# A change to a kernel

A Trainium2 kernel in Tile. Each change is traced through the code before it is run; then its result is given, and at the end why.

## The inputs

From the reference program:

~~~python
D_MODEL = 1024
BATCH = 1
SEQ = 512
DEPTH = 2
MLA_HEADS = 8
MLA_NOPE_DIM = 128
MLA_ROPE_DIM = 64
MLA_V_DIM = 128
MLA_Q_RANK = 384
MLA_KV_RANK = 256
ROPE_THETA = 10000.0
SWA_Q_HEADS = 16
SWA_KV_HEADS = 4
SWA_HEAD_DIM = 64
WINDOW = 128
REL_BUCKETS = 32
REL_MAX_DIST = 128
D_FF = 4 * D_MODEL
BLOCK = 128
LN_EPS = 1e-5
RMS_EPS = 1e-6
kernel_name = 'yoco_mla_swa_sink_t5_deepnorm'
_drawn_inputs = setup_inputs
def setup_inputs(seed: int = 0) -> dict:
    key = jax.random.key(seed)
    ks = jax.random.split(key, 20)
    n_a = DEPTH // 2
    n_b = DEPTH - n_a
    beta = (8 * DEPTH) ** -0.25
    f32 = jnp.float32
    def nrm(k, shape, fan_in, gain=1.0):
        return jax.random.normal(k, shape, f32) * (gain * fan_in ** -0.5)
    in_w = MLA_Q_RANK + MLA_KV_RANK + MLA_ROPE_DIM
    kv_k = nrm(ks[8], (D_MODEL, 1, SWA_KV_HEADS * SWA_HEAD_DIM), D_MODEL)
    kv_v = nrm(ks[9], (D_MODEL, 1, SWA_KV_HEADS * SWA_HEAD_DIM), D_MODEL, beta)
    return {
        'x': jax.random.normal(ks[0], (BATCH, SEQ, D_MODEL), f32),
        'mla_w_in': nrm(ks[1], (n_a, D_MODEL, in_w), D_MODEL),
        'mla_g_q': 1.0 + 0.05 * jax.random.normal(ks[2], (n_a, MLA_Q_RANK), f32),
        'mla_g_kv': 1.0 + 0.05 * jax.random.normal(ks[3], (n_a, MLA_KV_RANK), f32),
        'mla_w_uq': nrm(ks[4], (n_a, MLA_Q_RANK, MLA_HEADS, MLA_NOPE_DIM + MLA_ROPE_DIM), MLA_Q_RANK),
        'mla_w_uk': nrm(ks[5], (n_a, MLA_KV_RANK, MLA_HEADS, MLA_NOPE_DIM), MLA_KV_RANK),
        'mla_w_uv': nrm(ks[6], (n_a, MLA_KV_RANK, MLA_HEADS, MLA_V_DIM), MLA_KV_RANK, beta),
        'mla_w_o': nrm(ks[7], (n_a, MLA_HEADS * MLA_V_DIM, D_MODEL), MLA_HEADS * MLA_V_DIM, beta),
        'kv_w_shared': jnp.concatenate([kv_k, kv_v], axis=1).reshape(D_MODEL, 2 * SWA_KV_HEADS * SWA_HEAD_DIM),
        'swa_w_q': nrm(ks[10], (n_b, D_MODEL, SWA_Q_HEADS * SWA_HEAD_DIM), D_MODEL),
        'swa_sinks': 0.5 * jax.random.normal(ks[11], (n_b, SWA_Q_HEADS), f32),
        'swa_w_o': nrm(ks[12], (n_b, SWA_Q_HEADS * SWA_HEAD_DIM, D_MODEL), SWA_Q_HEADS * SWA_HEAD_DIM, beta),
        'rel_bias': 0.5 * jax.random.normal(ks[13], (REL_BUCKETS, SWA_Q_HEADS), f32),
        'mlp_w_up': nrm(ks[14], (DEPTH, D_MODEL, D_FF), D_MODEL),
        'mlp_w_down': nrm(ks[15], (DEPTH, D_FF, D_MODEL), D_FF, beta),
        'ln_mix_g': 1.0 + 0.05 * jax.random.normal(ks[16], (DEPTH, D_MODEL), f32),
        'ln_mix_b': 0.02 * jax.random.normal(ks[17], (DEPTH, D_MODEL), f32),
        'ln_mlp_g': 1.0 + 0.05 * jax.random.normal(ks[18], (DEPTH, D_MODEL), f32),
        'ln_mlp_b': 0.02 * jax.random.normal(ks[19], (DEPTH, D_MODEL), f32),
    }
def setup_inputs(seed=0):
    import zlib
    import numpy as np
    out = dict(_drawn_inputs(seed))
    spreads = {}
    factors = {'mla_g_q': 8.0, 'mla_g_kv': 8.0, 'mla_w_uk': 2.722, 'swa_sinks': 22.926, 'rel_bias': 4.223}
    for name, (base, spread) in spreads.items():
        noise = np.random.default_rng([zlib.crc32(name.encode()), seed]).standard_normal(out[name].shape)
        drawn = base * np.exp(spread * noise) if base else spread * noise
        out[name] = __import__('jax').numpy.asarray(drawn.astype(out[name].dtype))
    for name, factor in factors.items():
        out[name] = (out[name] * factor).astype(out[name].dtype)
    return out
~~~

## The kernel

This version passes the check below. Parts that the changes do not touch are left out, as marked.

~~~python
import math
from contextlib import ExitStack
import numpy as np
import concourse.bass as bass
from concourse import mybir
F32 = mybir.dt.float32
F32R = mybir.dt.float32r
AF = mybir.ActivationFunctionType
ALU = mybir.AluOpType
PSUM = bass.MemoryType.PSUM
DRAM = bass.MemoryType.DRAM
P = 128
D = 1024
S = 512
NT = S // P
# ... lines 16 to 20 left out
NFF = 4
# ... lines 22 to 24 left out
MLA_SCALE = (NOPE + ROPE) ** -0.5
SWA_SCALE = SHD ** -0.5
NEG = -3.0e38
LN_EPS, RMS_EPS = 1e-5, 1e-6
BANDW = 384
POOL_O, POOL_SO = (0, 2), (0, 1, 2, 6, 7)
# ... lines 31 to 41 stand in the diff
        xp = top.enter_context(tc.tile_pool(name="xp", bufs=1))
        sp = top.enter_context(tc.tile_pool(name="sp", bufs=1))
# ... lines 44 to 49 stand in the diff
            n_names[0] += 1
            return f"{s}_{n_names[0]}"
        def bank(cols=512, tag="mm", bufs=6):
            return ps.tile([P, cols], F32, tag=tag, bufs=bufs, name=nm(tag), padded_shape=[P, 512])
        def tbank():
            return bank(512, "tr", 2)
        def f32(ap):
            return ap.bitcast(F32)
        def split(dst_h, dst_l, src, engine=None, keep=False):
            high = nc.scalar.activation(dst_h, src, AF.Copy)
            if keep:
                pe(high)
            with behind(state.pop("open", None)):
                low = (engine or nc.vector).tensor_sub(dst_l, src, f32(dst_h))
            if pinned[0] and engine is None:
# ... lines 65 to 71 stand in the diff
            for ins in pair or ():
                both.enter_context(tc.issue_after(ins.ins))
            return both
        def pin(ins):
            if pinned[0]:
                pe(ins)
        def group(dst, pairs, first=True, last=True, **kw):
            for i, (st, mv) in enumerate(pairs):
                pe(nc.tensor.matmul(
                    dst, st, mv, start=first and i == 0, stop=last and i == len(pairs) - 1, **kw
                ))
        def three(sh, sl, mh, ml):
            return [(sh, mh), (sh, ml), (sl, mh)]
        stream, off_ring, later, preloads = [], [], [], []
        fetchers, at_hand, fetched = {}, {}, set()
        def tiles_of_weights(aside=None):
            if aside:
                return aside()
            wh = wp.tile([P, 1024], F32R, tag="wh", bufs=4, name=nm("wh"))
            wl = wp.tile([P, 1024], F32R, tag="wl", bufs=4, name=nm("wl"))
            return wh, wl
        def raw_tile():
            return wp.tile([P, 1024], F32, tag="raw", bufs=2, name=nm("raw"))
        def queue(name, ap, low=nc.vector, after=None):
            index = len(stream)
            def make(pieces=1, between=None):
                cols = ap.shape[-1]
                raw = at_hand.pop(index) if index in at_hand else raw_tile()
                wh, wl = tiles_of_weights()
# ... lines 101 to 110 left out
            def fetch(raw):
                at_hand[index] = raw
                fetched.add(index)
                pe(nc.sync.dma_start(raw[:, : ap.shape[-1]], ap))
# ... lines 115 to 125 left out
        def queue_seven(name, key, chunk):
# ... lines 127 to 130 left out
                        quads[a] = xp.tile([P, 4, 512], F32, tag="xt", bufs=8, name=nm("wq"))
                    elif (key, a) == ("U", "b"):
                        quads[a] = gp.tile([P, 4, 512], F32, tag="gb", bufs=1, name=nm("wq"))
                    else:
                        quads[a] = mlp_pool[0].tile([P, 4, 512], F32, tag="quad" + a, bufs=1, name=nm("wq"))
# ... lines 136 to 177 left out
            def alone(jp, aside=None):
                raw = raw_tile()
                pe(nc.sync.dma_start(raw.rearrange("p (a b) -> p a b", a=2), chunk(1, 0, jp)))
                wh, wl = tiles_of_weights(aside)
# ... lines 182 to 184 left out
            of = {
                1: lambda jp, aside=None: loaded("a", jp, (0, 0), 0, 1, aside=aside),
                5: lambda jp: grown("a", jp, 1, 1),
                6: lambda jp: grown("a", jp, 1, 0),
                4: lambda jp: grown("a", jp),
                2: alone,
                3: lambda jp: loaded("b", jp, (1, 1), 0, 1),
                7: lambda jp: grown("b", jp),
            }
            def add(n, asides=(None, None)):
                for jp, aside in enumerate(asides):
                    make = (lambda jp=jp, aside=aside: of[n](jp, aside)) if aside else (lambda jp=jp: of[n](jp))
                    stream.append((name, make))
                    off_ring.append(aside is not None)
# ... lines 199 to 205 stand in the diff
        for kp in range(4):
            queue("w_kv", io["w_kv"][kp])
        for kp in range(4):
            queue("w_q", io["w_q"][kp])
        queue("w_uv", io["w_uv"][0])
        queue("w_h", io["w_h"][0])
        queue("w_qr", io["w_qr"][0], nc.gpsimd)
        queue("w_qr", io["w_qr"][1][:, 0:512], nc.gpsimd)
        second_head = len(stream)
        for h in range(1, H):
            if h == 4:
                queue("w_uv", io["w_uv"][1])
            queue("w_h", io["w_h"][h], nc.gpsimd, {1: "cq", 2: "q", 3: "qr"}.get(h))
# ... lines 219 to 243 stand in the diff
        first_v = len(stream)
        for half_ in range(2):
            queue("w_v", io["w_v"][half_], after="norm")
        for m in range(8):
            queue("w_sq", io["w_sq"][m], nc.gpsimd if m > 1 else nc.vector)
        first_so = len(stream)
        for c in range(8):
            queue("w_so", io["w_so"][c], nc.gpsimd if c in POOL_SO else nc.vector, "sinks" if c == 3 else None)
        mlp_stream(1)
        ready = {}
        state = {"next": 0, "at": 0, "hold": 0}
# ... lines 255 to 258 left out
        def prepare(n):
            state["hold"] += n
            while state["next"] < state["hold"]:
                prep(state["next"])
                state["next"] += 1
        def weights(name):
# ... lines 265 to 272 left out
            got, wh, wl = ready.pop(i)
# ... lines 274 to 276 left out
            hs = [xp.tile([P, 4, S], F32R, tag="xt", bufs=8, name=nm("xth")) for _ in range(2)]
            ls = [xp.tile([P, 4, S], F32R, tag="xt", bufs=8, name=nm("xtl")) for _ in range(2)]
            return hs, ls
        class Feat:
            def __init__(self):
                self.hs, self.ls = xt_pair()
# ... lines 283 to 286 left out
            def turn(self, t):
                turn_tokens(t, self)
# ... lines 289 to 294 left out
        xraw = [xp.tile([P, 4, S], F32, tag="xt", bufs=8, name=nm("xraw")) for _ in range(2)]
# ... lines 296 to 321 left out
        spare = [xp.tile([P, 2, 1024], F32, tag="xt", bufs=8, name=nm("spare")) for _ in range(2)]
        prep(1, 2, lambda j: load_x(2 + j, 1))
        for kp in range(2, 4):
# ... lines 325 to 332 left out
        ident = cp.tile([P, P], F32, name="ident")
# ... lines 334 to 354 left out
        xs = [None] * NT
        def load_gb(which, l):
            if which == "mix":
                gb = [mlp_pool[0].tile([P, D], F32, tag=tag, bufs=1, name=nm("gb")) for tag in ("a12", "a22")]
            else:
                both = gp.tile([P, 2, D], F32, tag="gb", bufs=1, name=nm("gb"))
                gb = [both[:, 0, :], both[:, 1, :]]
            for to, of in zip(gb, "gb"):
                pe(nc.sync.dma_start(to, io[f"ln_{which}_{of}"][l].partition_broadcast(P)))
            return gb
        def last_tokens(gb):
            mp = mlp_pool[0]
            minus, diag = [mp.tile([P, P], F32, name=nm(name)) for name in ("minus", "diag")]
# ... lines 368 to 388 stand in the diff
            stats[t] = None
            r = rsqrt_of(mv[:, 1:2])
            while t == 0 and later:
# ... lines 392 to 401 stand in the diff
                pt = tbank().rearrange("p (a b) -> p a b", a=4)
                for a in range(4):
                    k = n * 4 + a
                    pe(nc.tensor.transpose(pt[:, a, :], xs[t][:, k * P : (k + 1) * P], ident))
                dst.last = split(dst.hs[n][:, :, tk], dst.ls[n][:, :, tk], pt)
        class Pair:
            def __init__(self, hs, ls):
                self.hs, self.ls = hs, ls
            def h(self, k, cols):
                return self.hs[k // 4][:, k % 4, cols]
            def l(self, k, cols):
                return self.ls[k // 4][:, k % 4, cols]
        class TokMajor:
            def __init__(self, src, evac, name):
                self.src, self.evac, self.name = src, evac, name
                self.w, self.b, self.done = [], {}, set()
            def group(self, b, t, kp, w, cols=slice(0, 512)):
                tk = slice(t * P, (t + 1) * P)
                wh, wl = w
                for kk in range(2):
                    k, c = 2 * kp + kk, slice(kk * 512 + cols.start, kk * 512 + cols.stop)
                    group(b, three(self.src.h(k, tk), self.src.l(k, tk), wh[:, c], wl[:, c]), k == 0, k == 7)
            def part(self, t, kp):
# ... lines 425 to 430 left out
                if kp == 3:
                    self.evac(t, slice(0, 512), self.b[t])
            def finish(self, gb=None, dst=None, early=None, gb_at=None):
                for kp in range(4):
                    for t in range(NT):
                        if (t, kp) not in self.done:
                            self.part(t, kp)
                    if kp == gb_at:
                        gb = gb()
                if gb is not None:
                    ws = [weights(self.name) for _ in range(4)]
# ... lines 442 to 470 stand in the diff
                    bs = [bank() for _ in range(NT)]
                    for kp in range(4):
                        w = weights(self.name)
                        for t in range(NT):
                            self.group(bs[t], t, kp, w)
                    for t in range(NT):
                        self.evac(t, slice(512, D), bs[t])
        def run_steps(units, ahead, scores, turn, mix, fill, per, lag, rest):
            total = sum(f[0] for f in fill)
# ... lines 480 to 501 left out
        def count(t, c):
            n = 256 if t == NT - 1 else 512
            if stats[t] is None:
                stats[t] = sp.tile([P, D // n, 6], F32, tag="bn", bufs=4, name=nm("bn"), padded_shape=[P, 4, 6])
            for i in range(c.start // n, c.stop // n):
                pin(nc.vector.bn_stats(stats[t][:, i, :], xs[t][:, i * n : (i + 1) * n]))
                if i == 0:
                    m2 = stats[t][:, 0, 2:3]
                    pin(nc.vector.tensor_scalar(m2, m2, LN_EPS * D, None, ALU.add))
        def add_scaled(t, c, b):
            pin(nc.vector.scalar_tensor_tensor(xs[t][:, c], xs[t][:, c], ALPHA, b, ALU.mult, ALU.add))
        def add_plain(t, c, b):
            nc.vector.tensor_add(xs[t][:, c], b, xs[t][:, c])
# ... lines 515 to 517 left out
        def add_last(t, c, b):
            add_plain(t, c, b)
            count(t, c)
        def feat_major(src, w, dst, cols=slice(0, S), ks=range(KD)):
# ... lines 522 to 548 left out
            def __init__(self, mp):
                self.mp = mp
            def scratch(self):
                return self.mp.tile([P, 4, 256], F32, tag="uv", bufs=3, name=nm("uv"))
            def sum(self, n, a11, a12, a21, a22):
                if n == 5:
                    self.a = self.scratch()
                    nc.vector.tensor_sub(self.a, a21, a22)
                    return self.a
                if n == 3:
                    nc.vector.tensor_sub(self.a, self.a, a11)
                    self.b = self.scratch()
                    nc.vector.tensor_add(self.b, a12, self.a)
                    return self.b
                if n == 7:
                    nc.vector.tensor_sub(self.b, a11, a21)
                    return self.b
                return {1: a11, 2: a12, 4: a22, 6: self.a if n == 6 else None}[n]
        class XFactors(Factors):
            def __init__(self, mp):
                super().__init__(mp)
                self.tiles = {}
                self.xf = [None] * 2
# ... lines 572 to 575 left out
                    self.tiles[tile] = xp.tile([P, 2, 4, 256], F32R, tag="xt", bufs=8, name=nm(("xth", "xtl")[p]))
                return self.tiles[tile][:, at[1]]
            def turn(self, t):
# ... lines 579 to 584 left out
                    self.xf[half_] = self.mp.tile([P, 2, 4, 256], F32R, tag="fac", bufs=3, name=nm("xf"))
# ... lines 586 to 605 left out
                if t == NT - 1:
                    for i in (1, 0):
                        tk = slice(i * P, (i + 1) * P)
                        if i == 0:
                            with tc.issue_after(self.low[1].ins):
                                nc.vector.tensor_add(self.b[:, :, tk], self.b[:, :, tk], self.a[:, :, tk])
                        state["s4"] = split(self.part(3, 0)[:, :, tk], self.part(3, 1)[:, :, tk], self.b[:, :, tk], keep=True)
                    state["hold"] = len(stream)
            def rest(self):
                a11, _, a21, a22 = [f32(self.xf[i][:, n]) for i in range(2) for n in range(2)]
                with behind(state["last"]):
                    state["s2", 0] = (nc.vector.tensor_sub(self.a, self.a, a11),)
                    state["s2", 1] = split(self.part(6, 0), self.part(6, 1), self.a)
# ... lines 619 to 625 stand in the diff
            def take(t, c, b):
                nc.vector.tensor_sub(xs[t][:, c], xs[t][:, c], b)
            class Block:
                def __init__(self, q):
                    self.q = q
                    self.g = {}
                    self.banks = {}
                    self.down = Factors(mp)
                    self.fac = {}
                def bank(self, key, i):
                    if (key, i) not in self.banks:
                        self.banks[key, i] = tbank() if key == ("U", 6) else bank()
                    return self.banks[key, i]
# ... lines 639 to 642 left out
                def up(self, n):
# ... lines 644 to 647 left out
                    key = {3: 3}.get(n) or own_bank[n]
                    for j in range(4):
                        b = self.bank(("U", key), j // 2)
                        wh, wl = w[j // 2]
# ... lines 652 to 663 left out
                def up_out(self, n, i):
                    pairs = slice(2 * i, 2 * i + 2)
                    of = lambda key: self.banks[("U", key), i].rearrange("p (a b) -> p a b", a=2)
                    done = None
                    first = state.get("first") if self.q == 0 and n in (7, 4) else None
# ... lines 669 to 677 left out
                    elif n == 6:
# ... lines 679 to 681 left out
                        nc.vector.tensor_sub(self.v[:, pairs], of(5), self.u[:, pairs])
                        done = "a11"
                        nc.vector.tensor_add(self.quarter(done)[:, pairs], of(3), self.v[:, pairs])
                    elif n == 7:
                        done = "a21"
                        nc.vector.tensor_sub(self.quarter(done)[:, pairs], self.v[:, pairs], of(7))
                    elif n == 4:
                        done = "a22"
                        with behind(first if i == 1 else None):
                            nc.vector.tensor_add(self.quarter(done)[:, pairs], of(7), self.u[:, pairs])
                    if done and i == 1:
# ... lines 693 to 742 stand in the diff
                        nc.vector.tensor_copy(u2[t], b)
                    elif n in (1, 6):
                        nc.vector.tensor_add(u2[t], b, u2[t])
                    elif n == 2:
                        add(t, lows, b)
                    elif n == 5:
                        add(2 + t, highs, b)
                    elif n == 3:
                        add(t, highs, b)
                    elif n == 7:
# ... lines 753 to 803 stand in the diff
            const = mp.tile([P, C_ALL], F32, name="const")
            with tc.issue_after(small.ins):
                nc.sync.dma_start(const, io["const"])
            cmask = const[:, C_MASK : C_MASK + 512]
            causal = mp.tile([P, P], F32, name="causal")
            cos = const[:, C_COS : C_COS + 256].rearrange("p (t d) -> p t d", t=NT)
# ... lines 810 to 816 left out
            cq.append(mp.tile([P, 2, S], F32R, name="cq2"))
            qrot = [xtok.tile([P, 2, 512], F32, tag="x", bufs=NT, name=nm("qrot")) for _ in range(2)]
            def load_x_tokens():
                for t in range(NT):
                    xs[t] = xtok.tile([P, D], F32, tag="x", bufs=NT, name=nm("x"))
# ... lines 822 to 925 left out
                v_h.append(xp.tile([P, NT, S], F32R, tag="xt", bufs=8, name=nm("vh")))
                v_l.append(xp.tile([P, NT, S], F32R, tag="xt", bufs=8, name=nm("vl")))
# ... lines 928 to 990 left out
            oh = [xp.tile([P, 4, S], F32R, tag="xt", bufs=8, name=nm("oh")) for _ in range(2)]
            ol = [xp.tile([P, 4, S], F32R, tag="xt", bufs=8, name=nm("ol")) for _ in range(2)]
# ... lines 993 to 1067 left out
            def values_first():
                w1.append(weights("w_uv"))
                values_in()
            fill = []
            for h in range(2, H):
                if h == 4:
                    fill.append((0, 99, -9, values_first))
                    for t in range(NT):
                        fill.append((1.3, 17, -9, lambda t=t: values(w1[0], t)))
                fill.append((1.3, 4 * h - AHEAD_S - 1, -9, lambda h=h: head_keys(h)))
# ... lines 1078 to 1083 stand in the diff
                for kp in range(3):
                    fill.append((1.3, 99, max(8 * kp + 10, 29 * t), lambda t=t, kp=kp: proj.part(t, kp)))
                    if t == kp == 0:
                        fill.append((0, 99, 17, preloads[0]))
            head_keys(1)
            pair_rotary(0)
            state["hold"] = hold
            head_queries(1)
            run_steps([(h, i) for h in range(H) for i in range(NT)], AHEAD_S, scores, turn, mix, fill, NT, 2,
                      [lambda kp=kp: proj.part(2, kp) for kp in range(2)])
# ... lines 1094 to 1096 left out
                fetchers[i + j](room[:, j, :])
        fetch_two(first_o + 6, gp.tile([P, 2, 1024], F32, tag="gb", bufs=1, name=nm("raw2")))
        gb = lambda: load_gb("mix", 0)
        x2 = Feat()
        with tc.tile_pool(name="mlp0", bufs=1) as mp:
            mlp_pool[0] = mp
# ... lines 1103 to 1109 stand in the diff
            kll = [mp.tile([P, S], F32R, name=nm("skl")) for _ in range(SKVH)]
            def keys(m, cols, b):
                sides = [(2 * m + a, own, to) for a, own in enumerate((lo, hi)) for to in (lo, hi)]
                for j, own, to in sides:
                    nc.scalar.activation(khh[j][to, cols], b[own, :], AF.Copy)
                for j, own, to in sides:
                    nc.vector.tensor_sub(kll[j][to, cols], b[own, :], f32(khh[j][own, cols]))
            vv, dv = [mp.tile([P, NT - 1, SKVH, P], F32R, name=nm("vv")) for _ in range(2)]
# ... lines 1118 to 1120 left out
            def values(t, half_):
# ... lines 1122 to 1125 left out
                tk = slice(t * P, (t + 1) * P)
                for k in range(4 * half_, 4 * half_ + 4):
                    wh, wl = wv[half_]
# ... lines 1129 to 1149 left out
            oh = [xp.tile([P, 4, S], F32R, tag="xt", bufs=8, name=nm("oh")) for _ in range(2)]
            ol = [xp.tile([P, 4, S], F32R, tag="xt", bufs=8, name=nm("ol")) for _ in range(2)]
# ... lines 1152 to 1223 left out
            def turn(h, _):
                m, a = h // 2, h % 2
                p = ps_of[h]
                if a == 0:
                    whole = mp.tile([P, 2, NT, 2, P], F32R, tag="pt", bufs=2, name=nm("pt"))
                    if m % 2:
                        part = mp.tile([P, 2, NT - 1, 2, P], F32R, tag="pm", bufs=1, name=nm("pm"))
                    else:
                        part = gp.tile([P, 2, NT, 2, P], F32R, tag="gb", bufs=1, name=nm("pm"))[:, :, 1:]
                    pts[m] = whole, part
                whole, part = [z[:, :, :, a, :] for z in pts[m]]
                pt = tbank().rearrange("p (a b) -> p a b", a=NT)
                for n in range(NT):
                    pe(nc.tensor.transpose(pt[:, n, :], p[:, n, :], ident))
                split(whole[:, 0], whole[:, 1], pt)
                own = tri[:, None, None, :].broadcast_to([P, 2, NT - 1, P])
                with behind((muls[h + 1],) if h + 1 < SQH else None):
                    nc.gpsimd.tensor_mul(part, f32(whole[:, :, 1:]), own)
# ... lines 1242 to 1292 left out
            for t, kp, u in ((0, 0, 11), (0, 1, 12), (1, 0, 14), (1, 1, 14), (2, 0, 14), (2, 1, 14), (0, 2, 15), (1, 2, 16), (2, 2, 16)):
# ... lines 1294 to 1297 left out
                if (t, kp) == (1, 0):
                    fill.append((0, 13, 13, lambda: fetch_two(
                        first_so + 6, xp.tile([P, 2, 1024], F32, tag="xt", bufs=8, name=nm("raw2"))
# ... lines 1301 to 1303 left out
            begin(
                x2, ["w_k"] * 2, [lambda cols, b, m=m: keys(m, cols, b) for m in range(2)],
# ... lines 1306 to 1308 left out
                for part in range(2):
                    queries(m, part)
            run_steps([(h, 0) for h in range(SQH)], AHEAD_B, scores, turn, mix, fill, 2, 2, [])
        gb = lambda: load_gb("mix", 1)
        with tc.tile_pool(name="mlp1", bufs=1) as mp:
            mlp_pool[0] = mp
# ... lines 1315 to 1321 stand in the diff
    c[:, C_MASK + 384 : C_MASK + 512] = np.where(i[None, :] <= i[:, None], 0.0, NEG).astype(np.float32)
    half = ROPE // 2
    inv = np.float32(10000.0) ** (-np.arange(half, dtype=np.float32) / np.float32(half))
    ang = np.arange(S, dtype=np.float32)[:, None] * inv.astype(np.float32)[None, :]
    co, si = np.cos(ang.astype(np.float64)), np.sin(ang.astype(np.float64))
# ... lines 1327 to 1369 left out
    up, down = a["mlp_w_up"], a["mlp_w_down"]
# ... lines 1371 to 1403 left out
    arrays, io = {}, {}
# ... lines 1405 to 1407 left out
        io[name] = nc.dram_tensor(f"in_{name}", v.shape, F32, kind="ExternalInput").ap()
# ... lines 1409 to 1413 left out
~~~

## The check

Each version is built for the chip and then run in the instruction-level simulator with its race detector on. The run must end, and the outputs must be finite and agree with the reference within bounds. A version can fail by a data race, a semaphore race, a deadlock, NaN or inf, wrong values, a read of memory that it has not written, or a refusal by the build. The simulator fills memory that was never written with NaN and refuses most reads of bytes that still belong to an earlier tile. Tile gives a tile its slot at its first write; tiles of one tag take their slots in the order in which the code first writes them, while other ready work may be reordered; a deadlock over slots is found when the kernel is built.

## Change 1, to the kernel above

~~~diff
--- before.py
+++ after.py
@@ -31,11 +31,11 @@
 WARM = 9
 ON_POOL = ("w_h", "w_o", "w_sq", "w_so")
 STEPS = "U'1 D5 U'2 D3 U'5 D6 D7 U'3 D4 U'6 U'7 U'4 D'1 D'2"
-FIRST_STEPS, LAST_STEPS = "U'1 U'2 U'5 U'3 U'6 U'7 U'4 D'1 D'2", "D5 D3 D6 D7 D4"
+FIRST_STEPS, LAST_STEPS = "U'1 U'2 U'5 U'3 U'6 U'7 U'4 D'1 D'2", "U'1 D5 U'2 D3 U'5 D6 D7 U'3 D4 U'6 U'7 U'4"
 AHEAD_S, AHEAD_B = 3, 2
 C_MASK, C_COS, C_SIN = 0, 512, 768
 C_ALL = 1024
-def build(tc, nc, io, out):
+def build(tc, core, io, out):
     with ExitStack() as top:
         cp = top.enter_context(tc.tile_pool(name="cp", bufs=1))
         wp = top.enter_context(tc.tile_pool(name="wp", bufs=1))
@@ -44,6 +44,20 @@
         xtok = top.enter_context(tc.tile_pool(name="xtok", bufs=1))
         ps = top.enter_context(tc.tile_pool(name="ps", bufs=1, space=PSUM))
         dr = top.enter_context(tc.tile_pool(name="dr", bufs=1, space=DRAM))
+        in_order = [False]
+        class Ordered:
+            def __init__(self, engine):
+                self.engine = engine
+            def __getattr__(self, name):
+                f = getattr(self.engine, name)
+                if not in_order[0]:
+                    return f
+                return lambda *args, **kw: tc.keep_in_program_order(f(*args, **kw))
+        class Engines:
+            vector, scalar, gpsimd = Ordered(core.vector), Ordered(core.scalar), Ordered(core.gpsimd)
+            def __getattr__(self, name):
+                return getattr(core, name)
+        nc = Engines()
         n_names = [0]
         lo, hi = slice(0, 64), slice(64, 128)
         def nm(s):
@@ -65,7 +79,8 @@
                 pe(low)
             return high, low
         def pe(ins):
-            tc.keep_in_program_order(ins)
+            if not (in_order[0] and ins.ins.engine in (mybir.EngineType.DVE, mybir.EngineType.Activation, mybir.EngineType.Pool)):
+                tc.keep_in_program_order(ins)
         pinned = [False]
         def behind(pair):
             both = ExitStack()
@@ -199,7 +214,7 @@
             add.preload = preload
             return add
         def steps_of():
-            rows = [(-1, FIRST_STEPS)] + [(q, STEPS) for q in range(NFF - 1)] + [(NFF - 1, LAST_STEPS)]
+            rows = [(-1, FIRST_STEPS)] + [(q, STEPS) for q in range(NFF - 2)] + [(NFF - 2, LAST_STEPS)]
             for q, row in rows:
                 for x in row.split():
                     yield x[0], q + ("'" in x), int(x[-1])
@@ -219,25 +234,26 @@
         first_o = len(stream)
         for c in range(8):
             queue("w_o", io["w_o"][c], nc.gpsimd if c in POOL_O else nc.vector, "q" if c in POOL_O else "ex" if c == 3 else None)
-        holds = []
+        holds, ends = [], []
+        def down(l, q):
+            return lambda r, c, jp: io["down"][l, q * 8 + 4 * c + 2 * (1 - r) + jp].rearrange(
+                "p (a b) -> p a b", a=2
+            )
         def mlp_stream(l):
             holds.append(len(stream) + 2)
             def up(q):
                 return lambda r, c, jp: io["up"][
                     l, q * 8 + 4 * c + 2 * jp : q * 8 + 4 * c + 2 * jp + 2, :, r * 512 : (r + 1) * 512
                 ].rearrange("c p x -> p c x")
-            def down(q):
-                return lambda r, c, jp: io["down"][l, q * 8 + 4 * c + 2 * (1 - r) + jp].rearrange(
-                    "p (a b) -> p a b", a=2
-                )
             add = {("U", q): queue_seven("up", "U", up(q)) for q in range(NFF)}
-            add |= {("D", q): queue_seven("down", "D", down(q)) for q in range(NFF)}
+            add |= {("D", q): queue_seven("down", "D", down(l, q)) for q in range(NFF - 1)}
             preloads.append(add["U", 0].preload)
             for i, (which, q, n) in enumerate(steps_of()):
                 if i < 2:
                     add[which, q](n, [lambda j=2 * i + jp: aside_of(j) for jp in range(2)])
                 else:
                     add[which, q](n)
+            ends.append(len(stream))
         mlp_stream(0)
         for m in range(2):
             queue("w_k", io["w_k"][m])
@@ -368,21 +384,26 @@
             nc.gpsimd.tensor_scalar(minus, ident, -1.0, None, ALU.mult)
             xg = mp.tile([P, 512], F32, name=nm("xg"))
             nc.gpsimd.tensor_mul(xg, xs[NT - 1][:, 512:D], gb[0][:, 512:D])
-            return minus, diag, xg, bank()
+            return minus, diag, xg, [bank(256) for _ in range(2)]
         def last_norm(gb, minus, diag, xg, b):
             x = xs[NT - 1]
-            pe(nc.tensor.matmul(b, ident, xg, start=True, stop=False))
+            for i in range(2):
+                pe(nc.tensor.matmul(b[i], ident, xg[:, i * 256 : (i + 1) * 256], start=True, stop=False))
             mv = sp.tile([P, 2], F32, tag="mv", bufs=4, name=nm("mv"))
             nc.vector.bn_aggr(mv, stats[NT - 1])
             r = rsqrt_of(mv[:, 1:2])
             nc.scalar.activation(diag, minus, AF.Copy, scale=mv[:, 0:1])
-            pe(nc.tensor.matmul(b, diag, gb[0][:, 512:D], start=False, stop=True))
-            late = slice(0, 512)
-            nc.vector.scalar_tensor_tensor(x[:, late], x[:, late], mv[:, 0:1], gb[0][:, late], ALU.subtract, ALU.mult)
-            for c, src in ((late, x[:, late]), (slice(512, 768), b[:, 0:256]), (slice(768, D), b[:, 256:512])):
-                pin(nc.vector.scalar_tensor_tensor(x[:, c], src, r, gb[1][:, c], ALU.mult, ALU.add))
+            lows, early, late = slice(0, 512), slice(512, 768), slice(768, D)
+            for c, to in zip((early, late), b):
+                pe(nc.tensor.matmul(to, diag, gb[0][:, c], start=False, stop=True))
+            nc.vector.scalar_tensor_tensor(x[:, lows], x[:, lows], mv[:, 0:1], gb[0][:, lows], ALU.subtract, ALU.mult)
+            nc.scalar.activation(x[:, early], b[0], AF.Copy, scale=r)
+            nc.gpsimd.tensor_add(x[:, early], x[:, early], gb[1][:, early])
+            for c, src in ((lows, x[:, lows]), (late, b[1])):
+                nc.vector.scalar_tensor_tensor(x[:, c], src, r, gb[1][:, c], ALU.mult, ALU.add)
                 nc.sync.dma_start(out[(NT - 1) * P : NT * P, c], x[:, c])
-        def layer_norm(t, gb, dst):
+            nc.scalar.dma_start(out[(NT - 1) * P : NT * P, early], x[:, early])
+        def layer_norm(t, gb, dst=None, last=False):
             x = xs[t]
             mv = sp.tile([P, 2], F32, tag="mv", bufs=4, name=nm("mv"))
             pin(nc.vector.bn_aggr(mv, stats[t]))
@@ -392,10 +413,14 @@
                 with behind((state["rs"],)):
                     later.pop(0)()
             pin(nc.vector.scalar_tensor_tensor(x, x, mv[:, 0:1], gb[0], ALU.subtract, ALU.mult))
+            if last:
+                nc.scalar.activation(x, x, AF.Copy, scale=r)
+                nc.gpsimd.tensor_add(x, x, gb[1])
+                if dst is None:
+                    pe(nc.sync.dma_start(out[t * P : (t + 1) * P, :], x))
+                return
             state["norm"] = nc.vector.scalar_tensor_tensor(x, x, r, gb[1], ALU.mult, ALU.add)
             pin(state["norm"])
-            if dst is None:
-                nc.sync.dma_start(out[t * P : (t + 1) * P, :], x)
         def turn_tokens(t, dst):
             tk = slice(t * P, (t + 1) * P)
             for n in range(2):
@@ -442,29 +467,17 @@
                     if callable(gb):
                         gb = gb()
                     for t in range(NT):
-                        end = dst is None and t == NT - 1
-                        n = 2 if end else 1
-                        if end:
-                            parts = last_tokens(gb)
-                        for i in range(n):
-                            c = slice(i * 512 // n, (i + 1) * 512 // n)
-                            b = bank(512 // n)
-                            for kp in range(4):
-                                self.group(b, t, kp, ws[kp], c)
-                            pinned[0] = early
-                            with tc.high_priority():
-                                self.evac(t, slice(512 + c.start, 512 + c.stop), b)
-                            pinned[0] = False
-                        pinned[0] = early
+                        b = bank()
+                        for kp in range(4):
+                            self.group(b, t, kp, ws[kp])
+                        pinned[0] = True
                         with tc.high_priority():
-                            if end:
-                                last_norm(gb, *parts)
-                            else:
-                                layer_norm(t, gb, dst)
-                        if early:
-                            prepare(early[t])
+                            self.evac(t, slice(512, D), b)
+                        with tc.high_priority():
+                            layer_norm(t, gb, dst)
+                        prepare(early[t])
                         pinned[0] = False
-                        if dst is not None and t in (1, 2):
+                        if t in (1, 2):
                             with tc.high_priority():
                                 dst.turn(t - 1)
                 else:
@@ -619,7 +632,7 @@
                     nc.vector.tensor_sub(self.b, a11, a21)
                     split(self.part(7, 0), self.part(7, 1), self.b)
                     split(self.part(4, 0), self.part(4, 1), a22)
-        def mlp(src, gb, dst, mp):
+        def mlp(src, gb, dst, mp, layer):
             u2 = [mp.tile([P, 512], F32, name=nm("u2")) for _ in range(2)]
             lows, highs = slice(0, 512), slice(512, D)
             own_bank = {1: 1, 2: 1, 5: 5, 7: 7, 4: 7, 6: 6}
@@ -693,50 +706,30 @@
                         with behind(first):
                             nc.scalar.activation(self.g[done], self.g[done], AF.Relu)
                             nc.scalar.activation(self.g[done], self.g[done], AF.Square)
-                def factor(self, n, quad=False):
-                    if quad:
-                        f = mp.tile([P, 2, 4, 256], F32R, tag="quada", bufs=1, name=nm("fac"))
-                    else:
-                        f = mp.tile([P, 2, 4, 256], F32R, tag="fac", bufs=3, name=nm("fac"))
+                def factor(self, n):
+                    f = mp.tile([P, 2, 4, 256], F32R, tag="fac", bufs=3, name=nm("fac"))
                     g = [self.g.get(a) for a in ("a11", "a12", "a21", "a22")]
-                    pair = split(f[:, 0], f[:, 1], g[2] if n == 0 else self.down.sum(n, *g))
+                    pair = split(f[:, 0], f[:, 1], self.down.sum(n, *g))
                     if (self.q, n) == (0, 1):
                         state["f1"] = state["first"] = pair
                     self.fac[n] = f
                 def down_(self, n):
                     w = [weights("down") for _ in range(2)]
                     f = self.fac.pop(n)
-                    last = self.q == NFF - 1
-                    key = {3: 5}.get(n) or (1 if last and n in (6, 7, 4) else own_bank[n])
+                    key = {3: 5}.get(n) or own_bank[n]
                     for t in range(2):
-                        tk = slice(t * P, (t + 1) * P)
                         b = self.bank(("D", key), t)
-                        end = last and dst is None and (n, t) == (4, 1)
-                        if end:
-                            add_plain(2 + t, lows, b)
-                            parts = last_tokens(self.gb)
-                        for i in range(2 if end else 1):
-                            cols = slice(i * 256, i * 256 + 256) if end else lows
-                            if end:
-                                b = bank(256)
-                            for m in range(4):
-                                wh, wl = w[m // 2]
-                                c = slice(m % 2 * 512 + cols.start, m % 2 * 512 + cols.stop)
-                                group(
-                                    b, three(f[:, 0, m, tk], f[:, 1, m, tk], wh[:, c], wl[:, c]),
-                                    (end or n not in (2, 3, 4) and not (last and n in (6, 7))) and m == 0, m == 3,
-                                    skip_group_check=True,
-                                )
-                            if end:
-                                with tc.high_priority():
-                                    add_last(2 + t, cols, b)
-                        if end:
-                            with tc.high_priority():
-                                last_norm(self.gb, *parts)
-                        elif last:
-                            self.last_out(n, t, b)
-                        else:
-                            self.down_out(n, t, b)
+                        self.product(b, f, t, w, n not in (2, 3, 4))
+                        self.down_out(n, t, b)
+                def product(self, b, f, t, w, first, cols=slice(0, 512)):
+                    tk = slice(t * P, (t + 1) * P)
+                    for m in range(4):
+                        wh, wl = w[m // 2]
+                        c = slice(m % 2 * 512 + cols.start, m % 2 * 512 + cols.stop)
+                        group(
+                            b, three(f[:, 0, m, tk], f[:, 1, m, tk], wh[:, c], wl[:, c]), first and m == 0, m == 3,
+                            skip_group_check=True,
+                        )
                 def down_out(self, n, t, b):
                     add = add_scaled if self.q == 0 else add_plain
                     if n == 1 and self.q == 0:
@@ -753,51 +746,162 @@
                         take(2 + t, highs, b)
                     elif n == 4:
                         add(2 + t, lows, b)
-                def last_out(self, n, t, b):
-                    if n == 1:
-                        nc.vector.tensor_add(u2[t], b, u2[t])
-                    elif n == 2:
-                        add_last(t, lows, b)
-                        nc.scalar.activation(b, u2[t], AF.Copy)
-                    elif n == 5:
+            class LastBlock(Block):
+                def __init__(self, q):
+                    super().__init__(q)
+                    self.w = {n: [] for n in range(1, 8)}
+                    self.raw = {}
+                    self.chunk = down(layer, q)
+                def fetch(self, n):
+                    if n == 4:
+                        of = [sums[layer, jp][:, 0:1024].rearrange("p (a b) -> p a b", a=2) for jp in range(2)]
+                    else:
+                        of = [self.chunk(*{1: (0, 0), 2: (1, 0), 3: (1, 1)}[n], jp) for jp in range(2)]
+                    if n in (2, 4):
+                        self.raw[n] = [raw_tile().rearrange("p (a b) -> p a b", a=2) for _ in range(2)]
+                    else:
+                        quad = mp.tile([P, 4, 512], F32, tag={1: "quada", 3: "quadb"}[n], bufs=1, name=nm("wq"))
+                        for m in {1: (1, 5, 6), 3: (3, 7)}[n]:
+                            self.raw[m] = [quad[:, 2 * jp : 2 * jp + 2] for jp in range(2)]
+                    for jp in range(2):
+                        pe(nc.sync.dma_start(self.raw[n][jp], of[jp]))
+                def grow(self, n, r, c):
+                    for jp in range(2):
+                        nc.gpsimd.dma_start(self.raw[n][jp], self.chunk(r, c, jp), accum_op=ALU.add)
+                def split(self, n, engine):
+                    for jp in range(2):
+                        if n in (5, 3):
+                            wh, wl = tiles_of_weights()
+                        else:
+                            pair = xp.tile([P, 2, 1024], F32R, tag="xt", bufs=8, name=nm("wx"))
+                            wh, wl = pair[:, 0], pair[:, 1]
+                        split(wh, wl, self.raw[n][jp].rearrange("p a b -> p (a b)"), engine)
+                        self.w[n].append((wh, wl))
+                def fill_bank(self, key, t, src):
+                    nc.scalar.activation(self.bank(("D", key), t), src, AF.Copy)
+                def times(self, n, t, key):
+                    b = self.bank(("D", key), t)
+                    self.product(b, self.fac[n], t, self.w[n], False)
+                    return b
+                def before(self):
+                    state["hold"] = ends[layer]
+                    self.fetch(1)
+                    self.fetch(2)
+                    self.fetch(3)
+                    self.factor(2)
+                    self.split(1, nc.vector)
+                    for t in range(2):
+                        nc.gpsimd.tensor_sub(xs[t][:, lows], xs[t][:, lows], u2[t])
+                        nc.gpsimd.tensor_sub(xs[2 + t][:, highs], xs[2 + t][:, highs], xs[t][:, highs])
+                    self.grow(5, 0, 1)
+                    self.split(2, nc.gpsimd)
+                    self.fetch(4)
+                def start(self):
+                    self.split(5, nc.gpsimd)
+                    self.grow(6, 1, 1)
+                    for key, src in ((1, u2), (2, [xs[t][:, lows] for t in range(2)])):
+                        for t in range(2):
+                            self.fill_bank(key, t, src[t])
+                def rest(self, gb):
+                    gb = gb()
+                    self.split(3, nc.gpsimd)
+                    b = self.times(1, 0, 1)
+                    self.factor(5)
+                    nc.scalar.activation(u2[0], b, AF.Copy)
+                    self.grow(7, 0, 1)
+                    b = self.times(1, 1, 1)
+                    nc.scalar.activation(u2[1], b, AF.Copy)
+                    self.split(4, nc.gpsimd)
+                    self.factor(3)
+                    for t in range(2):
+                        self.fill_bank(5, t, xs[t][:, highs])
+                    for t in range(2):
+                        b = self.times(2, t, 2)
+                        nc.vector.tensor_add(xs[t][:, lows], b, u2[t])
+                        count(t, lows)
+                    self.factor(6)
+                    self.split(6, nc.gpsimd)
+                    for t in range(2):
+                        b = self.times(5, t, 5)
                         add_plain(2 + t, highs, b)
-                    elif n == 3:
-                        add_plain(t, highs, b)
-                    elif n == 6:
-                        with tc.high_priority():
-                            take(t, highs, b)
-                            count(t, highs)
-                            layer_norm(t, self.gb, dst)
-                    elif n == 7:
+                    self.factor(7)
+                    self.split(7, nc.gpsimd)
+                    end = dst is None
+                    self.fill_bank(4, 0, xs[2][:, lows])
+                    for t in range(2):
+                        b = self.times(3, t, 5)
+                        nc.scalar.activation(xs[t][:, highs], b, AF.Copy)
+                    ends = [bank(256) for _ in range(2)] if end else [self.bank(("D", 4), 1)]
+                    n = len(ends)
+                    cols = [slice(i * 512 // n, (i + 1) * 512 // n) for i in range(n)]
+                    for c, b in zip(cols, ends):
+                        nc.scalar.activation(b, xs[3][:, c], AF.Copy)
+                    self.factor(4)
+                    if not end:
+                        state["hold"] = first_v
+                        prepare(0)
+                    for t in range(2):
+                        b = self.times(6, t, 1)
+                        take(t, highs, b)
+                        count(t, highs)
+                        layer_norm(t, gb, dst, True)
+                    for t in range(2):
+                        b = self.times(7, t, 1)
+                        nc.scalar.activation(u2[t], b, AF.Copy)
                         take(2 + t, highs, b)
                         count(2 + t, highs)
-                        if dst is not None:
-                            with tc.high_priority():
-                                dst.turn(t)
-                    elif n == 4:
-                        with tc.high_priority():
-                            add_last(2 + t, lows, b)
-                            layer_norm(2 + t, self.gb, dst)
-            blocks = [Block(q) for q in range(NFF)]
+                        if t == 0:
+                            b = self.times(4, 0, 4)
+                            nc.vector.tensor_add(xs[2][:, lows], b, u2[0])
+                            count(2, lows)
+                            layer_norm(2, gb, dst, True)
+                        if not end:
+                            dst.turn(t)
+                    if end:
+                        parts = last_tokens(gb)
+                    for c, b in zip(cols, ends):
+                        self.product(b, self.fac[4], 1, self.w[4], False, c)
+                        nc.vector.tensor_add(xs[3][:, c], b, u2[1][:, c])
+                        count(3, c)
+                    if end:
+                        last_norm(gb, *parts)
+                    else:
+                        layer_norm(3, gb, dst, True)
+                        prepare(1)
+            blocks = [(LastBlock if q == NFF - 1 else Block)(q) for q in range(NFF)]
+            last = blocks[NFF - 1]
             steps = list(steps_of())
             at = {}
             for i, (which, q, n) in enumerate(steps):
                 if which == "D":
                     i_q = steps.index(("U", q, {1: 6, 2: 2}.get(n, 4)))
-                    i_last = steps.index(("U", q + 1, {2: 2, 3: 2}.get(n, 6))) - 1 if q < NFF - 1 else len(steps)
+                    i_last = steps.index(("U", q + 1, {2: 2, 3: 2}.get(n, 6))) - 1
                     at.setdefault(i_q if (q, n) == (0, 1) else max(min(i - 2, i_last), i_q), []).append((q, n))
             for i, (which, q, n) in enumerate(steps):
+                if (which, q, n) == ("U", NFF - 1, 4):
+                    last.start()
                 if which == "U":
                     blocks[q].up(n)
                 else:
                     blocks[q].down_(n)
-                    if (q, n) == (NFF - 1, 2):
-                        blocks[q].gb = gb()
-                        if dst is not None:
-                            state["hold"] = first_v
-                            prepare(0)
+                if (which, q, n) == ("D", NFF - 2, 4):
+                    in_order[0] = True
+                    last.before()
+                if (which, q, n) == ("U", NFF - 1, 6):
+                    last.factor(1)
                 for q_, n_ in sorted(at.get(i, ()), key=lambda x: [y[2] for y in steps if y[0] == "D" and y[1] == x[0]].index(x[1])):
                     blocks[q_].factor(n_)
+            last.rest(gb)
+            in_order[0] = False
+        sums = {(l, jp): dr.tile([P, 1040], F32, name=nm("sums")) for l in range(2) for jp in range(2)}
+        def sum_quarters(l, i):
+            r, c = ((0, 0), (0, 1), (1, 1), (1, 0))[i]
+            for jp in range(2):
+                to, of = sums[l, jp][:, 0:1024].rearrange("p (a b) -> p a b", a=2), down(l, NFF - 1)(r, c, jp)
+                if i == 0:
+                    pe(nc.sync.dma_start(to, of))
+                else:
+                    nc.gpsimd.dma_start(to, of, accum_op=ALU.add)
         ed = dr.tile([SQH, BANDW], F32, name="ed")
         band = dr.tile([SQH, P, 256], F32, name="band")
         with tc.tile_pool(name="mla", bufs=1) as mp:
@@ -1078,6 +1182,9 @@
                 if h % 2 == 0:
                     fill.append((0.9, 4 * h - AHEAD_S - 1, -9, lambda h=h: pair_rotary(h // 2)))
                 fill.append((2.0, 4 * h - AHEAD_S - 1, -9, lambda h=h: head_queries(h)))
+                if h < 6:
+                    for l in range(2):
+                        fill.append((0, 99, -9, lambda l=l, i=h - 2: sum_quarters(l, i)))
             fill.append((0, 99, -9, fetch_next))
             fill.append((0, 99, -9, load_x_tokens))
             for t in range(2):
@@ -1103,7 +1210,7 @@
             state["hold"] = holds[0]
             x1 = XFactors(mp)
             proj.finish(gb, x1, (0, 2, 0, 2), 1)
-            mlp(x1, lambda: load_gb("mlp", 0), x2, mp)
+            mlp(x1, lambda: load_gb("mlp", 0), x2, mp, 0)
         mlp_pool[0] = None
         with tc.tile_pool(name="swa", bufs=1) as mp:
             khh = [mp.tile([P, S], F32R, name=nm("skh")) for _ in range(SKVH)]
@@ -1315,7 +1422,7 @@
             state["hold"] = holds[1]
             x3 = XFactors(mp)
             proj.finish(gb, x3, (0, 2, 0, 2))
-            mlp(x3, lambda: load_gb("mlp", 1), None, mp)
+            mlp(x3, lambda: load_gb("mlp", 1), None, mp, 1)
 def _const_block():
     c = np.zeros((P, C_ALL), np.float32)
     i = np.arange(P)
~~~

### Trace

1. Hunks in diff order.
   - `LAST_STEPS` now runs the fourth up block beside the third down block; `build` takes `core`.
   - `Ordered`/`Engines` wrap vector, scalar and gpsimd; `pe` skips these engines when `in_order[0]` is set.
   - `steps_of` stops at NFF - 2. `down(l, q)` moves out of `mlp_stream`, D is queued for three quarters, and `ends` records stream lengths.
   - `last_tokens`/`last_norm` use two 256-column banks; `layer_norm` gains a scalar and gpsimd tail.
   - `finish` loses its end branch; the quad factor and `last_out` go.
   - `LastBlock` appears, with tags raw, quada, quadb, xt, wh, fac and PSUM mm.
   - `sums`, four DRAM tiles, are filled by `sum_quarters` inside the attention fill. The `mlp` calls pass a layer.

2. Step table with NFF = 4. The rows are FIRST (q=-1, giving U0), STEPS for q=0 and 1, then LAST for q=2. STEPS at q=1 gives U2, D1 and the pair D2-1, D2-2. LAST at q=2 gives U3 and D2 steps 5, 3, 6, 7, 4. No D3 appears in the stream or in `steps`, and `add` holds D keys 0 to 2. `steps.index(("U", q + 1, ...))` therefore has q at most 2, and U3 exists. This closes.

3. Are the names bound? The body of `Engines` reads `core` and `Ordered` from `build`; `nc` is a local of `build` before use. `LastBlock.split` calls `split(wh, wl, ...)`, and a class scope is not searched from a method, so that is the outer function. `ends` in `before` is the list; in `rest` it is a separate local. `self.chunk = down(layer, q)` finds the builder's function, while `self.down` is still a `Factors`. `sums` is assigned before `mlp` is called. `nc.vector` and the others are class attributes, so each is one stable object.

4. `return lambda *args, **kw: tc.keep_in_program_order(f(*args, **kw))` needs the call to give the instruction back, since `split` returns `high, low`. The old `pe` discarded that result, so the printed lines do not show it. The rest of the region mostly discards these values as well; `factor` stores its pair only at (0, 1), outside the region. Whether a hidden line needs one is unseen.

5. Algebra of the last quarter. `Factors.sum` gives f5 = a21-a22, f3 = a12-a11+a21-a22, f6 = a21-a22-a11, f7 = a11-a21. The calls run 5, 3, 6, 7, 4, the order that the in-place updates of `self.a` and `self.b` need. Weights: 1 is b00; `grow(5, 0, 1)` gives b00+b01; `grow(6, 1, 1)` adds b11; 3 is b11; `grow(7, 0, 1)` gives b11+b01; 4 is all four, from `sums`; 2 is b10.
   M1+M6+M7+M4 reduces to a21·b00 + a22·b10. M5+M3-M1-M6 reduces to a11·b01 + a12·b11. M5-M1-M6-M7 reduces to a21·b01 + a22·b11. All three are right.

6. Now the accumulators. Let U be `u2` after three quarters. `before` makes x[t] lows X-U and x[2+t] highs X22-X12.
   - Bank 1 is filled with U and becomes U+M1, copied to `u2`.
   - Bank 2 holds X-U+M2; adding `u2` gives X+M1+M2.
   - Bank 5 starts as X12; after M5 it is added to X22-X12, giving X22+M5; after M3 it is copied to x[t] highs.
   - Bank 1 plus M6 is taken from x[t] highs; plus M7 it is taken from x[2+t] highs and copied to `u2`.
   - Bank 4 holds X21+M4, and `u2` completes it.

   All four quadrants match step 5. ALPHA was applied at q=0, in the unchanged `add_scaled` path.

7. Does `fill_bank` followed by `product(..., False)` accumulate? The Trainium skill's PSUM page says that ScalarE writes leave the written bits alone, and a matmul without the first flag adds only where the bit is set. So each mm slot must last have been covered over 512 columns. The down products before it (5, 1, 6, 7) start over `cols=slice(0, 512)`. Up banks hold two 256-column halves; their start flags stand in lines left out. U1/U2 and U7/U4 accumulate in one bank, which cannot work if the second half's start cleared the first half's bits. For U5 and U3 the flag is unseen. In `mlp` the transposes, which cover 128 columns each, go to tag tr, and so does `("U", 6)`; the fills use `bank()`, tag mm. The two 256-column end banks reuse full slots. No fault shows here.

8. PSUM slots, six under mm. At `start` U7 holds 2, D1 takes 2, D2 takes 2: six. U5 and U3 were drained in U6's `up_out`, earlier in vector order. In `rest`, D5×2 follow U4's drain. `fill_bank(4, 0)` uses a slot freed by the D2 adds. The two end fills come after the D5 copies: D1×2, D4, ends×2 is five. `last_tokens` banks are first written after `times(7, ...)` has drained bank 1 and bank 4: four. No cycle on the scalar queue.

9. Other tags.
   - fac, 3 slots: (2, 1, 5), then 3 after the M1 products, 6 after M2, 7 after M5, 4 after M3. Each follows its release in PE order.
   - wh, 4 slots: split 5 takes 2 after U6 or U7, U4 has 2, split 3 takes those of 5's neighbours after U4.
   - raw, 2 slots: `fetch(2)`, then `fetch(4)` coded after `split(2, nc.gpsimd)` has been issued, so the release precedes it.
   - xt, 8 slots: splits 1, 2, 4, 6 make eight; split 7 takes those of 1; `dst.turn` needs four, and 2 and 6 are done by then, leaving 7, 4 and x2: exactly eight.

   During `before`, splits 1 and 2 need four while the factors for U6, U7 and U4 remain; their placement is in lines left out, as is the U quad. With the engines now in fixed order, this is the place where a slot cycle could arise. The six remaining parts of 4 KiB fill three tiles at best, so four fit even with one more tile.

10. DMA accumulates. `sum_quarters` writes with sync at i=0 and adds with gpsimd at i=1 to 3 (h = 2 to 5). The Trainium skill's DMA page requires gpsimd for accumulate and a semaphore wait between accumulates on the same bytes. Each step names the same `sums` tile, so the tracked write-after-write supplies that wait. `fetch(4)` reads them much later, in both layers. The four `dr.tile` calls make four separate tiles. In SBUF, `grow(5)` follows `split(1)`'s reads of the same quad, `grow(6)` follows split 5, and `grow(7)` split 3.

11. Operands. gpsimd sees only SBUF: x, `u2`, raw and gb; `split(n, nc.gpsimd)` reads raw and wh. The vector adds have one PSUM input each. `activation(x[:, early], b[0], AF.Copy, scale=r)` takes a [P,1] scale, as the `diag` line does. `xg` is taken before x highs is overwritten. `diag` brings -mean·g, and r with gb[1] finishes it. All four column groups reach `out`: lows and late by sync, early by scalar. The other tokens go by `pe(nc.sync.dma_start(out...))` when `dst is None`.

12. Statistics for t=3: highs counts indices 2 and 3; lows by 256 counts 0 and 1; index 0 gets the epsilon once. For t=0 to 2 there are two groups of 512. All are written before `bn_aggr`.

13. Weighing. No certain fault appears. The riskiest access is the matmul adding onto a ScalarE-filled bank; step 7 shows no fault in it, but for U5 and U3 the start flag is unseen. Another doubt is a slot cycle in xt under fixed engine order, resting on lines left out. The forecast is a pass.

Verdict before the run: it passes the check (chance of passing: 73 in 100).

### Result

The version passed the check.

## Why change 1 passed

A near version deadlocked:

~~~text
DeadlockException: Deadlock detected!
Tile mm_1541_9875 (needed by I-9877, InstActivation from kernel.py::55) is waiting for a slot of tag 'mm' of pool 'ps' (bufs=6); all of that tag's slots are held by mm_1513_9674, mm_1514_9676, mm_1529_9791, mm_1530_9793, mm_1539_9872, mm_1540_9874.
If the tiles on a line above must be live at the same time, raise bufs= for their tag or give some of them another tag.
  line 1517, in kernel: with _tile.TileContext(nc, schedule_with_timeline_sim=True) as tc:
~~~

From that version to this one:

~~~diff
--- before.py
+++ after.py
@@ -755,5 +755,5 @@
                 def fetch(self, n):
                     if n == 4:
-                        of = [sums[layer, jp].rearrange("p (a b) -> p a b", a=2) for jp in range(2)]
+                        of = [sums[layer, jp][:, 0:1024].rearrange("p (a b) -> p a b", a=2) for jp in range(2)]
                     else:
                         of = [self.chunk(*{1: (0, 0), 2: (1, 0), 3: (1, 1)}[n], jp) for jp in range(2)]
@@ -829,4 +829,7 @@
                     end = dst is None
                     self.fill_bank(4, 0, xs[2][:, lows])
+                    for t in range(2):
+                        b = self.times(3, t, 5)
+                        nc.scalar.activation(xs[t][:, highs], b, AF.Copy)
                     ends = [bank(256) for _ in range(2)] if end else [self.bank(("D", 4), 1)]
                     n = len(ends)
@@ -834,7 +837,4 @@
                     for c, b in zip(cols, ends):
                         nc.scalar.activation(b, xs[3][:, c], AF.Copy)
-                    for t in range(2):
-                        b = self.times(3, t, 5)
-                        nc.scalar.activation(xs[t][:, highs], b, AF.Copy)
                     self.factor(4)
                     if not end:
@@ -894,9 +894,9 @@
             last.rest(gb)
             in_order[0] = False
-        sums = {(l, jp): dr.tile([P, 1024], F32, name=nm("sums")) for l in range(2) for jp in range(2)}
+        sums = {(l, jp): dr.tile([P, 1040], F32, name=nm("sums")) for l in range(2) for jp in range(2)}
         def sum_quarters(l, i):
             r, c = ((0, 0), (0, 1), (1, 1), (1, 0))[i]
             for jp in range(2):
-                to, of = sums[l, jp].rearrange("p (a b) -> p a b", a=2), down(l, NFF - 1)(r, c, jp)
+                to, of = sums[l, jp][:, 0:1024].rearrange("p (a b) -> p a b", a=2), down(l, NFF - 1)(r, c, jp)
                 if i == 0:
                     pe(nc.sync.dma_start(to, of))
~~~

The deciding point is PSUM tag `mm`, with six slots, in `rest` of the second layer, where `end` makes `ends` two banks. After the second products are added out, bank 1 holds two slots, bank 5 two and bank 4 one. Two end fills on top would make seven.

The passing code first runs `b = self.times(3, t, 5)` and `nc.scalar.activation(xs[t][:, highs], b, AF.Copy)` for both tokens. That gives back bank 5's two slots, so the count at the end fills is two, one and two: five.

The near version filled `ends` before that loop. Its message shows `mm_1541_9875`, wanted by I-9877, an `InstActivation`, while six tiles hold every slot. By count these are likely banks 1 (1513, 1514), 5 (1529, 1530), 4 (1539) and the first end bank (1540). The copy that frees bank 5 is also a ScalarE instruction, later in the code, and `tc.keep_in_program_order` holds it behind the blocked fill: a cycle.

The rule, from the message and the code, is that a fill on an in-order engine must not need a slot which only a later instruction of that engine frees.

On a chip. No chip run of this version is shown, and a pass in the simulator leaves that open.

The trace in hindsight. The forecast was right. Step 8 decided it: "The two end fills come after the D5 copies: D1×2, D4, ends×2 is five" recounts correctly and is the order that the near version lacked.

Step 11 is false: "All four column groups reach `out`". There are three: lows, early and late.

Step 13 named accumulation onto a filled bank as the riskiest access, yet the near run broke on the slot count of step 8.

Steps 4, 7 and 9 rested in part on left-out lines. The pass settles, for the checker, step 4's returned instruction, step 7's written bits and step 9's `xt` cycle. No second fault was named.

To carry over. When a change pins an engine to program order, count the live tiles of each PSUM tag at every fill on that engine, and check that the copies which free slots stand before the fill that needs one.
